# A change to a kernel

A Trainium2 kernel in raw Bass. Each change is traced through the code before it is run; then its result is given, and at the end why.

## The inputs

From the reference program:

~~~python
D_MODEL = 1024
BATCH = 1
SEQ = 2048
DEPTH = 1
DEC_BATCH = 8
DEC_SEQ = 8
PAST_LEN = 8192
PAGE_SIZE = 128
HEAD_DIM = 64
H_A = 8
Q_LORA = 384
KV_LORA = 256
QK_NOPE = 64
QK_ROPE = 32
V_HEAD = 64
H_B = 4
DILATED_PATTERNS = ((128, 1), (512, 4), (2048, 16))
WIN_MAX = 2048
ROT_DIM = HEAD_DIM // 4
H_C = 4
N_MEM = 256
MIX_A = H_A * V_HEAD
MIX_B = H_B * HEAD_DIM
MIX_C = H_C * HEAD_DIM
MIX_WIDTH = MIX_A + MIX_B + MIX_C
ROPE_THETA = 500000.0
EPS = 1e-6
Q_BLOCK = 128
ATT_SCALE = HEAD_DIM ** -0.5
MLA_SCALE = (QK_NOPE + QK_ROPE) ** -0.5
PROJ_SIZES = (Q_LORA, KV_LORA, QK_ROPE, MIX_B, MIX_B, MIX_B, MIX_C, MIX_WIDTH)
D_PROJ = sum(PROJ_SIZES)
SPLIT_POINTS = tuple(int(c) for c in np.cumsum(PROJ_SIZES)[:-1])
kernel_name = 'hymba_mla_dilated_memxattn_decode_step'
_drawn_inputs = setup_inputs
def setup_inputs(seed: int = 0) -> dict:
    key = jax.random.key(seed)
    ks = jax.random.split(key, 21)
    n_pages = PAST_LEN // PAGE_SIZE
    n_used = DEC_BATCH * n_pages
    n_pool = n_used + n_used // 4
    buf_len = min(WIN_MAX, PAST_LEN)
    def normal(k, shape, scale=1.0):
        return jax.random.normal(k, shape, jnp.float32) * scale
    def gain(k, n):
        return 1.0 + normal(k, (DEPTH, n), 0.01)
    page_table = jax.random.permutation(ks[5], n_pool)[:n_used].reshape(DEC_BATCH, n_pages).astype(jnp.int32)
    return {
        'x_prompt': normal(ks[0], (BATCH, SEQ, D_MODEL)),
        'x_sample': normal(ks[1], (DEC_BATCH, DEC_SEQ, D_MODEL)),
        'mem_prompt': normal(ks[2], (BATCH, N_MEM, D_MODEL)),
        'cache_ckv': normal(ks[3], (DEPTH, n_pool, PAGE_SIZE, KV_LORA)),
        'cache_krope': normal(ks[4], (DEPTH, n_pool, PAGE_SIZE, QK_ROPE)),
        'page_table': page_table,
        'cache_win_k': normal(ks[6], (DEPTH, DEC_BATCH, buf_len, H_B, HEAD_DIM)),
        'cache_win_v': normal(ks[7], (DEPTH, DEC_BATCH, buf_len, H_B, HEAD_DIM)),
        'cache_mem_k': normal(ks[8], (DEPTH, DEC_BATCH, N_MEM, H_C, HEAD_DIM)),
        'cache_mem_v': normal(ks[9], (DEPTH, DEC_BATCH, N_MEM, H_C, HEAD_DIM)),
        'norm_in': gain(ks[10], D_MODEL),
        'w_in': normal(ks[11], (DEPTH, D_MODEL, D_PROJ), D_MODEL ** -0.5),
        'q_a_norm': gain(ks[12], Q_LORA),
        'w_uq': normal(ks[13], (DEPTH, Q_LORA, H_A, QK_NOPE + QK_ROPE), Q_LORA ** -0.5),
        'kv_a_norm': gain(ks[14], KV_LORA),
        'w_uk': normal(ks[15], (DEPTH, KV_LORA, H_A, QK_NOPE), KV_LORA ** -0.5),
        'w_uv': normal(ks[16], (DEPTH, KV_LORA, H_A, V_HEAD), KV_LORA ** -0.5),
        'mem_norm': gain(ks[17], D_MODEL),
        'w_mem_kv': normal(ks[18], (DEPTH, D_MODEL, 2 * MIX_C), D_MODEL ** -0.5),
        'w_out': normal(ks[19], (DEPTH, MIX_WIDTH, D_MODEL), MIX_WIDTH ** -0.5),
        'norm_final': 1.0 + normal(ks[20], (D_MODEL,), 0.01),
    }
def setup_inputs(seed=0):
    import zlib
    import numpy as np
    out = dict(_drawn_inputs(seed))
    spreads = {}
    factors = {'cache_ckv': 7.248,
     'cache_krope': 8.0,
     'norm_in': 5.728,
     'q_a_norm': 8.0,
     'kv_a_norm': 5.792,
     'mem_norm': 5.769,
     'norm_final': 5.872}
    for name, (base, spread) in spreads.items():
        noise = np.random.default_rng([zlib.crc32(name.encode()), seed]).standard_normal(out[name].shape)
        drawn = base * np.exp(spread * noise) if base else spread * noise
        out[name] = jnp.asarray(drawn.astype(out[name].dtype))
    for name, factor in factors.items():
        out[name] = (out[name] * factor).astype(out[name].dtype)
    return out
~~~

## The kernel

This version passes the check below. Parts that the changes do not touch are left out, as marked.

~~~python
from collections import namedtuple
from contextlib import ExitStack
import math
import numpy as np
import concourse.bass as bass
from concourse import mybir
F32 = mybir.dt.float32
F32R = mybir.dt.float32r
I32 = mybir.dt.int32
ALU = mybir.AluOpType
ACT = mybir.ActivationFunctionType
AXX = mybir.AxisListType.X
AXY = mybir.AxisListType.XY
P = 128
D = 1024
DK = D // P
SEQ = 2048
NT_PROMPT = SEQ // P
# ... lines 19 to 22 left out
H_A, NOPE, ROPE, VH = 8, 64, 32, 64
QL, KVL = 384, 256
H_B, H_C, HD = 4, 4, 64
# ... lines 26 to 43 left out
FB_CQ, FB_CKV, FB_QC, FB_QB, FB_KB, FB_KR, FB_N = 0, 3, 5, 7, 9, 11, 12
FEATURES = FB_KR * P + ROPE
FEATURE_STORES = 4
Programs = namedtuple("Programs", "sync gpsimd tensor scalar vector")
Projected = namedtuple("Projected", "x_first mem_stored featT_stored")
WindowHooks = namedtuple("WindowHooks", "wait_stored")
FirstUnit = namedtuple("FirstUnit", "load load_third cast cast_third split split_third")
# ... lines 51 to 79 left out
def input_projection(nc, io, in_rms, mkT, mv, x_raw, ident, zero, owner, kept):
    RAW = 3
    with ExitStack() as stack:
# ... lines 83 to 91 left out
        rows = b.sb("rows", [P, 2, D])
# ... lines 93 to 97 left out
        cq, ckv, qc, kr = (feats[:, :, f * P:f * P + n] for f, n in ((FB_CQ, QL), (FB_CKV, KVL), (FB_QC, 256), (FB_KR, ROPE)))
# ... lines 99 to 141 left out
        def _(sp):
# ... lines 143 to 149 left out
            def load_x(n, u):
                sp.wait_ge(x_low, n + 1)
                sp.dma_start(x_raw[:, u, :, :], io["xT"].rearrange("(k p) t -> p k t", p=P)[:, :, bass.ds(n * P, P)]).then_inc(x_loaded[u], 16)
            def load(n, u):
                sp.wait_ge(rope_done, n + 1)
                sp.dma_start(rot[:, u, :], io["rot"][bass.ds(n * P, P), :]).then_inc(rot_loaded[u], 16)
                sp.wait_ge(rows_used, n + 1)
                sp.dma_start(rows[:, u, :], io["x"][bass.ds(n * P, P), :]).then_inc(rows_loaded[u], 16)
# ... lines 158 to 168 left out
            for k in range(2, DK):
# ... lines 170 to 172 left out
                if k == DK - 1:
                    sp.dma_start(kv_gain[:], io["kv_gain"].rearrange("(o n) -> o n", o=1).broadcast_to([P, KVL])).then_inc(consts, 16)
                    sp.dma_start(q_gain[:], io["q_gain"].rearrange("(o n) -> o n", o=1).broadcast_to([P, QL])).then_inc(consts, 16)
                    sp.dma_start(ident, io["ident"]).then_inc(consts, 16)
# ... lines 177 to 203 left out
        def _(pool):
            def store(n, u, again=True):
# ... lines 206 to 208 left out
                pool.dma_start(io["ckv_out"][t, :], ckv[:, u, :]).then_inc(stored, 16)
# ... lines 210 to 293 left out
        def _(dve):
# ... lines 295 to 305 left out
            def tile(n, k, u, acc_of, ahead=1, between=None):
# ... lines 307 to 324 left out
                dve.tensor_copy(in_rms[:, bass.ds(n, 1)], r[:, u, 0:1]).then_inc(r_done, 1)
                dve.wait_ge(staging_free, n + 1)
                dve.scalar_tensor_tensor(cq[:, u, :], acc_of[0][:, 0:QL], r[:, u, 1:2], q_gain[:], ALU.mult, ALU.mult).then_inc(dve_evac, 1)
                dve.scalar_tensor_tensor(ckv[:, u, :], acc_of[1][:, 0:KVL], r[:, u, 2:3], kv_gain[:], ALU.mult, ALU.mult).then_inc(dve_evac, 1)
# ... lines 329 to 377 left out
        def _(pe):
# ... lines 379 to 436 left out
            pe.wait_ge(rope_done, NT_PROMPT + 3)
            pe.wait_ge(act_evac, NT_PROMPT * NC + 2 * NC)
# ... lines 439 to 446 left out
class Host:
    CH, CW = 512, 256
    RAW = SEQ + 4 * CW
    KR = 8 * PAGE // P * ROPE
    EARLY, ITEMS_EARLY = 3, 2
    def __init__(self, b, zero, ident):
        self.buf, self.zero, self.ident = b.sb("buf", [P, self.RAW]), zero, ident
# ... lines 454 to 456 left out
        self.pages_loaded = [b.sem(f"page_loaded{l}") for l in range(2 * self.ITEMS_EARLY)]
        self.items_kr_loaded = [b.sem(f"item_kr_loaded{n}") for n in range(self.ITEMS_EARLY)]
        self.first_keys = b.sem("first_keys")
# ... lines 460 to 463 left out
class LatentWeights:
    CH = 512
# ... lines 466 to 488 left out
def prompt_windows_and_memory(nc, io, mkT, mv, x_raw, projected, ahead, host, owner):
    REC = 256 + 2 * H_B
    NBUF, NREC, NPROBS, PART = 4, 6, 3, SEQ // 4
# ... lines 492 to 521 left out
    with ExitStack() as stack:
# ... lines 523 to 529 left out
        ident = host.ident
# ... lines 531 to 537 left out
        outT = b.sb("outT", [P, 2, 2, P])
        scores = b.ps("scores", [P, 2, 2, H_B // 2, 2 * P])
        turned = b.ps("turned", [P, 2, H_B, 2, HD])
# ... lines 541 to 544 left out
        turned_done, turned_act, turned_dve, out_done, out_kept_act, out_kept_dve = (
            b.sem(n) for n in ("turned_done", "turned_act", "turned_dve", "out_done", "out_kept_act", "out_kept_dve"))
# ... lines 547 to 615 left out
        def gpsimd(pool):
# ... lines 617 to 657 left out
            EARLY = 6
# ... lines 659 to 670 left out
        def tensor(pe, product):
# ... lines 672 to 697 left out
            def turn(g):
                n, u = blocks_of(g), g % 2
                pe.wait_ge(turned_act, g)
                pe.wait_ge(turned_dve, g)
# ... lines 702 to 708 left out
            def value(g):
# ... lines 710 to 712 left out
                pe.wait_ge(turned_dve, g + 1)
# ... lines 714 to 718 left out
                for k in range(2):
                    for j in range(2 - n, 2):
                        for h in (2 * k, 2 * k + 1):
                            val = mv[:, j, h * HD:(h + 1) * HD] if seg == "mem" else v_tile[:, (g - NT_PROMPT) % NBUF, j, h * HD:(h + 1) * HD]
# ... lines 723 to 748 left out
        def scalar(act):
# ... lines 750 to 756 left out
            def keep_turned(g):
# ... lines 758 to 761 left out
                act.activation(probsT[:, u, :, 2 - n:, 0:HD], turned[:, 0, :, 2 - n:, :], ACT.Copy).then_inc(turned_act, 1)
            def keep_out_rows(g):
                if out_on_act[g]:
                    keep_out(act, g)
                    act.activation(outT[:, g % 2, :, :], outs[:, 0:2, :], ACT.Copy).then_inc(out_kept_act, 1)
# ... lines 767 to 773 left out
        def vector(dve):
# ... lines 775 to 789 left out
            def keep_turned(g):
# ... lines 791 to 794 left out
                dve.tensor_copy(probsT[:, u, :, 2 - n:, HD:], turned[:, 1, :, 2 - n:, :]).then_inc(turned_dve, 1)
            def keep_out_rows(g):
                if not out_on_act[g]:
                    keep_out(dve, g)
                    dve.tensor_copy(outT[:, g % 2, :, :], outs[:, 0:2, :]).then_inc(out_kept_dve, 1)
            def result(g):
                r, u = g % NREC, g % 2
                if SLOTS[g][0] == "mem":
# ... lines 803 to 807 left out
                    dve.tensor_tensor(rec[:, r, 0:256].rearrange("p (h d) -> p h d", d=HD), back[:, 0:256].rearrange("p (h d) -> p h d", d=HD),
                                      total[:, u, :].rearrange("p (h o) -> p h o", o=1).broadcast_to([P, H_B, HD]), ALU.mult).then_inc(result_done, 1)
# ... lines 810 to 823 left out
        return WindowHooks(wait_stored), Programs(sync, gpsimd, tensor, scalar, vector)
class SampleState:
    def __init__(self, b):
        rows = H_A * DEC_T
# ... lines 828 to 833 left out
        self.half_rows_of = b.sb("half_rows_of", [P, 2 * Host.ITEMS_EARLY], I32, padded=False)
# ... lines 835 to 841 left out
class PromptState:
    CH = 512
    def __init__(self, b):
        self.val = b.sb("val", [P, NT_PROMPT, H_A, VH])
# ... lines 846 to 859 left out
def prompt_latent_projections(nc, io, prompt, sample, ahead, host, owner):
    CH = 512
# ... lines 862 to 873 left out
    with ExitStack() as stack:
# ... lines 875 to 880 left out
        val, q_nope, q_rope, k_nope = prompt.val, prompt.q_nope, prompt.q_rope, prompt.k_nope
# ... lines 882 to 897 left out
        ident = host.ident
# ... lines 899 to 913 left out
        kr_loaded, kr_high, kr_low = b.sem("kr_loaded"), prompt.kr_high, prompt.kr_low
# ... lines 915 to 930 left out
        def sync(sp, before, first):
# ... lines 932 to 941 left out
            for c in range(NCK):
# ... lines 943 to 953 left out
                if c == 1:
                    sp.wait_ge(share_link, 6)
                    sp.dma_start(io["shares"].rearrange("(w p) c -> p w c", p=P), ahead.stat[:].rearrange("p w g c -> p w (g c)")).then_inc(ahead.shares_stored, 16)
                    for j in range(PG):
                        lanes = slice(P // PG * j, P // PG * (j + 1))
                        sp.dma_start(pages[lanes, 0:N_PAGES - PG + 1], io["pages"][:, j:N_PAGES - PG + 1 + j].broadcast_to([P // PG, N_PAGES - PG + 1])).then_inc(paged, 16)
# ... lines 960 to 1088 left out
        def scalar(act, first):
# ... lines 1090 to 1113 left out
            for c in range(NCK):
                for i in range(PER):
# ... lines 1116 to 1126 left out
                    if i < OUTS_V:
                        act.activation(val[:, c * 4 + i, :, :].rearrange("p h n -> p (h n)"), src, ACT.Copy).then_inc(act_kept, 1)
# ... lines 1129 to 1143 left out
        def vector(dve, first):
# ... lines 1145 to 1187 left out
            for c in range(NCK):
                if c == NCK - 1:
# ... lines 1190 to 1192 left out
                    link(dve.tensor_scalar(sample.rows_of[:], pages[:].rearrange("p (g j) -> p g j", j=PG)[:, :, 0], float(PAGE // M_ROWS), lane_row[:, 0:1], ALU.mult, ALU.add), laned, 3)
                    halves = sample.half_rows_of[:].rearrange("p (n i) -> p n i", i=2)
                    for i in range(2):
                        dve.tensor_scalar(halves[:, :, i], sample.rows_of[:, 0:host.ITEMS_EARLY], 2.0, float(i), ALU.mult, ALU.add)
                cols = slice(c * CH, (c + 1) * CH)
                for i in range(PER):
# ... lines 1199 to 1210 left out
                    if i < OUTS_V:
                        dve.tensor_copy(val[:, c * 4 + i, :, :].rearrange("p h n -> p (h n)"), src).then_inc(dve_kept, 1)
# ... lines 1213 to 1237 left out
            first.split_third(dve)
            dve.wait_ge(roped, 2 * NCK)
        return product, Programs(sync, gpsimd, tensor, scalar, vector)
def prompt_latent_attention(nc, io, prompt, sample, host, owner):
    QB = 2
    CW = QB * P
    CH = 512
    NI = SEQ // CW
    UNITS = [(m, i) for m in range(H_A // 2) for i in (range(NI) if m % 2 == 0 else reversed(range(NI)))]
    NU = len(UNITS)
    def key_blocks(i, j):
        return QB * i + j + 1
# ... lines 1250 to 1253 left out
    STEPS_OF_SCORES = [(u, j, c) for u, (m, i) in enumerate(UNITS) for j in range(QB) for c in range(chunks(i, j))]
    SCORES = [(u, j, c, s) for u, j, c in STEPS_OF_SCORES for s in range(2)]
    PAIRS = [i + 1 for m, i in UNITS]
# ... lines 1257 to 1259 left out
    unit_end = [first_of.get(u + 1, len(STEPS_OF_SCORES)) for u in range(NU)]
    score_at = {entry: n for n, entry in enumerate(SCORES)}
    rows_of_chunks = [(u, j) for u, (m, i) in enumerate(UNITS) for j in range(QB) if chunks(i, j) > 1]
    row_of_chunks = {row: n for n, row in enumerate(rows_of_chunks)}
    def groups(u):
        return -(-PAIRS[u] // 2)
    GROUPS = [(u, list(range(2 * g, min(2 * g + 2, PAIRS[u])))) for u in range(NU) for g in range(groups(u))]
    slots_of = [sum(2 * groups(v) for v in range(u)) for u in range(NU + 1)]
    SCORED_AHEAD = 2
    def scored_by(t):
        for u in range(NU):
# ... lines 1271 to 1276 left out
    def order():
# ... lines 1278 to 1285 left out
        for n in range(len(GROUPS) + 1):
# ... lines 1287 to 1289 left out
            for what in PLACES[max(len(turns), len(values))][min(end - k, 4)]:
# ... lines 1291 to 1297 left out
                elif what == "v" and values:
                    u, p = values.pop(0)
                    yield ("value", u, p)
                    if p == PAIRS[u] - 1:
# ... lines 1302 to 1307 left out
    pair_at = {(u, p): sum(PAIRS[:u]) + p for u in range(NU) for p in range(PAIRS[u])}
    def turns_until(r):
        return sum(what == "turn" for what, u, p in ring[:r])
    def last_turn(u):
        return ring_at["turn", u, PAIRS[u] - 1]
    with ExitStack() as stack:
# ... lines 1314 to 1316 left out
        probs = b.sb("probs", [P, 2, 2 * QB, SEQ])
        with ExitStack() as until_last_heads:
            even = Buffers(nc, until_last_heads, "mla", owner=owner)
            even_k_hi, even_k_lo = (even.sb(n, [P, SEQ], F32R) for n in ("even_k_hi", "even_k_lo"))
# ... lines 1321 to 1326 stand in the diff
        k_hi, k_lo = (even_k_hi, odd_k_hi), (even_k_lo, odd_k_lo)
        val, kr_parts = prompt.val, prompt.kr_parts
        turned_into = [half[:].rearrange("p (a b) t -> p a b t", a=2)[:, a, :, :] for half in (prompt.k_nope, prompt.q_nope) for a in range(2)]
        RING = len(turned_into)
        outT = b.sb("outT", [P, 2, CW])
        out = b.sb("out", [P, 2, QB, 2, VH])
        mask = b.sb("mask", [P, CH])
        zero = host.zero
        ident = host.ident
        NR = 8 * QB * 2
# ... lines 1337 to 1340 left out
        inv = b.sb("inv", [P, NR])
        scores = b.ps("scores", [P, 3, CH])
        turned = b.ps("turned", [P, 2, 2, CH])
# ... lines 1344 to 1350 left out
        ring_done, turned_act, turned_dve, pv_done, out_kept, inverted = (
            b.sem(n) for n in ("ring_done", "turned_act", "turned_dve", "pv_done", "out_kept", "inverted"))
# ... lines 1353 to 1357 left out
        def load_first(sp):
# ... lines 1359 to 1365 left out
        def load_third(sp):
# ... lines 1367 to 1369 left out
            sp.wait_ge(prompt.k_stored, 48)
# ... lines 1371 to 1382 left out
        def cast_first(act):
            act.wait_ge(host.first_loaded, 48)
            act.wait_ge(prompt.projected, LAT_KEYS)
# ... lines 1386 to 1389 left out
        def cast_third(act):
            cast_first_k(act, 2)
        def split_first(dve):
# ... lines 1393 to 1398 left out
        def split_third(dve):
            split_first_k(dve, 2)
        def sync(sp):
            def load_q(u):
# ... lines 1403 to 1406 left out
                if u == 6:
                    sp.wait_ge(prompt.qn_stored, 16 * SEQ // CH)
                    sp.wait_ge(prompt.qr_last_stored, 64)
# ... lines 1410 to 1417 left out
            def store(u):
                m, i = UNITS[u]
                sp.wait_ge(turned_dve, ring_at["back", u, 0] + 1)
# ... lines 1421 to 1423 left out
            sp.wait_ge(prompt.k_stored, 16 * SEQ // CH)
            sp.dma_start(k_raw[:, 3 * CH:], io["mla_k"][0:P, 3 * CH:]).then_inc(first_k_loaded[3], 16)
            for what, a, p in STEPS:
                if what == "score" and STEPS_OF_SCORES[a][1:] == (0, 0):
                    u = STEPS_OF_SCORES[a][0] + 2
                    if 3 < u < NU:
# ... lines 1430 to 1434 left out
            for s in range(2):
                sp.wait_ge(stored[s], 16 * (NU // 2))
        def gpsimd(pool, given_back):
            pool.wait_ge(host.mask_loaded, 16)
            pool.tensor_copy(mask[:], host.mask_ahead).then_inc(masks, 1)
            def split_q(u):
                v = u % QBUF
                if u == 1:
                    pool.wait_ge(host.second_loaded, 32)
                    pool.wait_ge(prompt.projected, LAT_KEYS)
                else:
                    pool.wait_ge(q_loaded[u % 2], 32 * (u // 2))
                if u == 2:
                    pool.wait_ge(prompt.projected, LAT_ALL)
# ... lines 1449 to 1464 left out
            for u in range(1, NU):
# ... lines 1466 to 1470 left out
                if u % NI in (5, 6) and u // NI + 1 < H_A // 2:
                    for c in (0, 1) if u % NI == 5 else (2, 3):
                        split_k(u // NI + 1, c)
# ... lines 1474 to 1479 stand in the diff
            pool.wait_ge(scores_done, 2 * unit_end[NI * (H_A // 2 - 1) - 1])
            for l in range(1, host.EARLY):
                pool.indirect_dma_start(pages_ahead[:, l - 1, :], None, ckv_rows, rows[l]).then_inc(host.pages_loaded[l], 16)
# ... lines 1483 to 1488 stand in the diff
                m, i = UNITS[u]
                if j == 0 and c == 0:
                    if u == 0:
# ... lines 1492 to 1512 left out
            def slot_free(r):
                if r >= 2:
                    pe.wait_ge(turned_act, turns_until(r - 1))
                    pe.wait_ge(turned_dve, r - 1)
            def turn(u, p):
                i = UNITS[u][1]
                r = ring_at["turn", u, p]
                pe.wait_ge(exp_done, 2 * QB * (u + 1))
                slot_free(r)
                for kb in range(2):
                    at = 2 * p + kb
                    for w in range(2 * QB):
                        s, j = divmod(w, QB)
# ... lines 1526 to 1530 left out
                        for lane in range(2):
                            rows = slice(64 * lane, 64 * lane + 64)
                            mm = pe.transpose(turned[:, r % 2, lane, (kb * 2 * QB + w) * 64:(kb * 2 * QB + w + 1) * 64],
                                              probs[rows, u % 2, w, src * P:(src + 1) * P], ident[rows, rows])
                mm.then_inc(ring_done, 1)
            def value(u, p):
                m, i = UNITS[u]
                g, r = pair_at[u, p], ring_at["turn", u, p]
                pe.wait_ge(turned_act, turns_until(r + 1))
                pe.wait_ge(turned_dve, r + 1)
                if p == 0 and u:
                    pe.wait_ge(out_kept, u)
                for kb in range(2):
                    at = 2 * p + kb
                    q0 = max(0, at - QB * i) * P
                    for s in range(2):
                        mm = pe.matmul(outs[64 * s:64 * s + 64, q0:CW], val[:, at, 2 * m + s, :],
                                       turned_into[g % RING][:, kb, s * CW + q0:(s + 1) * CW], start=at == 0, stop=at == 2 * PAIRS[u] - 1)
                mm.then_inc(pv_done, 1)
            def back(u):
                r = ring_at["back", u, 0]
# ... lines 1552 to 1558 stand in the diff
                    score(a)
                elif what == "turn":
                    turn(a, p)
                elif what == "value":
# ... lines 1563 to 1565 left out
        def kept_lanes(u, p, lane):
            g, r = pair_at[u, p], ring_at["turn", u, p]
            dst = turned_into[g % RING].rearrange("p b (j l) -> p (b j) l", l=P)[:, :, 64 * lane:64 * lane + 64]
            return dst, turned[:, r % 2, lane, :].rearrange("p (m l) -> p m l", l=64)
        def scalar(act):
            def exponentials(u, j, s):
                at, w = ((u * QB + j) * 2 + s) % NR, s * QB + j
# ... lines 1573 to 1578 left out
            def keep_turned(u, p):
                g, r = pair_at[u, p], ring_at["turn", u, p]
                act.wait_ge(ring_done, r + 1)
                if g == 0:
                    act.wait_ge(prompt.k_stored, 16 * SEQ // CH)
                if g == 2:
                    act.wait_ge(prompt.qn_stored, 16 * SEQ // CH)
                if g >= RING:
                    act.wait_ge(pv_done, g - RING + 1)
                dst, src = kept_lanes(u, p, 0)
                act.activation(dst, src, ACT.Copy).then_inc(turned_act, 1)
            def keep_out(u):
                act.wait_ge(pv_done, pair_at[u, PAIRS[u] - 1] + 1)
                if u >= 2:
                    act.wait_ge(ring_done, ring_at["back", u - 2, 0] + 1)
                act.activation(outT[:, u % 2, :], outs[:, 0:CW], ACT.Copy).then_inc(out_kept, 1)
            waiting = []
            for what, a, p in STEPS:
# ... lines 1597 to 1610 left out
                elif what == "value" and p == PAIRS[a] - 1:
                    keep_out(a)
        def vector(dve):
            def keep_scores(n):
                u, j, c, s = SCORES[n]
                i = UNITS[u][1]
                at, w, wide = ((u * QB + j) * 2 + s) % NR, s * QB + j, width(u, j, c)
# ... lines 1618 to 1621 left out
                add = mask[:, CH - wide:] if last else zero.broadcast_to([P, CH])
# ... lines 1623 to 1628 left out
            def keep_turned(u, p):
                g, r = pair_at[u, p], ring_at["turn", u, p]
                dve.wait_ge(ring_done, r + 1)
                if g == 0:
                    dve.wait_ge(prompt.k_stored, 16 * SEQ // CH)
                if g == 2:
                    dve.wait_ge(prompt.qn_stored, 16 * SEQ // CH)
                if g >= RING:
                    dve.wait_ge(pv_done, g - RING + 1)
                dst, src = kept_lanes(u, p, 1)
                dve.tensor_copy(dst, src).then_inc(turned_dve, 1)
            def finish(u):
                r, rows = ring_at["back", u, 0], slice(2 * QB * u % NR, 2 * QB * u % NR + 2 * QB)
                dve.wait_ge(exp_done, 2 * QB * (u + 1))
                dve.reciprocal(inv[:, rows], total[:, rows]).then_inc(inverted, 1)
                dve.wait_ge(inverted, u + 1)
# ... lines 1645 to 1653 stand in the diff
                    dve.wait_ge(ring_done, last_turn(NU - 5) + 1)
                    dve.wait_ge(ring_done, last_turn(NU - 3) + 1)
                if k < 4:
                    src = pages_ahead[:, 0, :] if l else host.page
                    dve.wait_ge(host.pages_loaded[l], 16)
                    dve.transpose(first_keys[:, l, half, KEYS_AT:], src[:, half * KEYS_AT:(half + 1) * KEYS_AT]).then_inc(host.first_keys, 1)
                else:
                    dve.wait_ge(host.items_kr_loaded[0], 16)
                    dve.transpose(first_keys[:, half, 0, KR_AT:KEYS_AT], host.pages_kr[half]).then_inc(host.first_keys, 1)
            dve.wait_ge(masks, 1)
            pieces = 0
            for what, a, p in STEPS:
# ... lines 1666 to 1671 left out
                elif what == "turn":
                    keep_turned(a, p)
                    if a >= NU - 2 and pieces < 6:
                        for k in range(pieces, pieces + 2):
                            turn_first_keys(k)
                        pieces += 2
                elif what == "back":
                    finish(a)
        return FirstUnit(load_first, load_third, cast_first, cast_third, split_first, split_third), (pages_ahead, first_keys), Programs(sync, gpsimd, tensor, scalar, vector)
class LateWeights:
    PAGES = 4
    def __init__(self, b, host):
        self.ckv = b.sb("ckv", [P, self.PAGES, 8, KVL])
        self.items = [self.ckv[:, i:i + 2, :, :].rearrange("p i m c -> p (i m) c") for i in range(0, self.PAGES, 2)]
        self.pairs = [self.ckv[:, i, :, :].rearrange("p (k m) c -> p k (m c)", k=2) for i in range(self.PAGES)]
# ... lines 1687 to 1690 left out
        self.junk, self.y, self.rows = spare[:, D:], self.raw[0], self.pairs[1]
        self.blocks, self.mixed = self.raw[4], self.raw[5].rearrange("p (b c j t) -> p b c j t", b=4, c=2, t=UNIT)
        self.mix = host.buf[:, SEQ:SEQ + D]
        with b.nc.sbuf_tensor("late_turned", [P, 2, 2, D], F32, side=b.side) as turned:
            self.turned = turned[:].rearrange("p i h d -> p i (h d)").rearrange("p i (m c) -> p i m c", c=KVL)
        self.x_hi, self.x_lo = (b.sb(n, [P, DK, P], F32R) for n in ("x_hi", "x_lo"))
        self.wg_hi, self.wg_lo = (b.sb(n, [P, D], F32R) for n in ("wg_hi", "wg_lo"))
        self.sample_mix = self.junk[0:NS, 0:MIX_A]
        self.gate_loaded = [b.sem(f"gate_loaded{i}") for i in range(4)]
        self.x_loaded, self.w_low = b.sem("x_loaded"), b.sem("w_low")
        self.x_high, self.x_low, self.gained, self.w_high, self.mix_stored = (b.sem(n) for n in ("x_high", "x_low", "gained", "w_high", "mix_stored"))
def sample_attention(nc, io, sample, late, host, ahead, stack, memory, owner):
    pages_ahead, first_keys = ahead
    GK = 8 * PAGE
    NG = PAST // GK
    NP = DEC_B * NG
    NPAIR, PER_SAMPLE = NP // 2, NG // 2
    Q = H_A * DEC_T
    W = H_B * DEC_T
# ... lines 1710 to 1714 left out
    M = GK // P
    HALF = M // 2
# ... lines 1717 to 1726 left out
    rows_of = sample.rows_of
    ident = host.ident
    ident2 = b.sb("ident2", [P, Q])
    w_v = [sample.q_rot[:], sample.q_lat[:].rearrange("p r s q -> p (r s) q")[:, 0:H_A, :]]
    shared = b.sb("shared", [P, DEC_B, Q])
    latT = b.sb("latT", [P, 2, H_A, NS])
    krT = b.sb("krT", [P, 2, 2, M * ROPE])
    keysT = b.sb("keysT", [P, 2, M, KVL])
    turned = [late.turned, keysT[:]]
# ... lines 1736 to 1743 left out
    pT = b.sb("pT", [P, 2, M, Q])
    probs = b.sb("probs", [P, M, P])
# ... lines 1746 to 1760 left out
    more = b.sb("more", [P, 2, 2 * M, KVL])
    kr = b.sb("kr", [P, ITEMS, 2 * M * ROPE])
# ... lines 1763 to 1767 left out
    q_quad, q_rot, nb, total, acc = sample.q_quad, sample.q_rot, sample.nb, sample.total, sample.acc
# ... lines 1769 to 1778 left out
    q_loaded = sample.q_loaded
    k_turned, scores_done, max_done, biased, exp_done, shrunk, p_done, pT_kept, pv_done, acc_done = (
        b.sem(n) for n in ("k_turned", "scores_done", "max_done", "biased", "exp_done", "shrunk", "p_done", "pT_kept", "pv_done", "acc_done"))
# ... lines 1782 to 1791 left out
    CONSTS, EARLY, ITEMS_EARLY = 4, host.EARLY, host.ITEMS_EARLY
    def page_at(l):
        by_row = lambda page: page.rearrange("p (m c) -> p m c", c=KVL)
        if l == 0:
            return by_row(host.page)
        if l < EARLY:
            return by_row(pages_ahead[:, l - 1, :])
        if l < 2 * ITEMS_EARLY:
            return late.ckv[:, l - 1, :, :]
        n, i = divmod(l, 2)
        return items[n % ITEMS][:, i * M:(i + 1) * M, :]
    loads_of = lambda n: 32 * ((n - ITEMS_EARLY) // ITEMS + 1)
    LAST_EARLY = NP - 2 * ITEMS
    PAST_LINKS, WIN_LINKS = 9, 13
    K_LOADS, V_LOADS = (DEC_T + 2) * 16, (DEC_T + 3) * 16
    rider_before = lambda n: RIDES.get(n - 1)
    def kr_at(l):
        n, i = divmod(l, 2)
        return kr[:, n % ITEMS, i * M * ROPE:(i + 1) * M * ROPE] if n >= ITEMS_EARLY else host.pages_kr[l]
    def sync(sp, output):
# ... lines 1812 to 1818 left out
        def load_window(s):
# ... lines 1820 to 1822 left out
            else:
                sp.wait_ge(pv_done, EARLY)
# ... lines 1825 to 1840 left out
        for h in range(2):
            sp.dma_start(ident2[h * Q:(h + 1) * Q, :], io["ident"][h * Q:(h + 1) * Q, h * Q:(h + 1) * Q]).then_inc(consts, 16)
            sp.dma_start(swap[h * Q:(h + 1) * Q, :], io["ident"][(1 - h) * Q:(2 - h) * Q, :]).then_inc(consts, 16)
        sp.dma_start(late.gain[:], io["in_gain"]).then_inc(late.gate_loaded[0], 16)
        load_window(0)
        for s in range(1, DEC_B):
            load_window(s)
            if s + 1 < DEC_B:
                sp.wait_ge(scores_done, PER_SAMPLE * s)
                sample.load_queries(sp, io, s + 1)
# ... lines 1851 to 1855 left out
        for i in range(4):
            sp.wait_ge(pv_done, LAST_EARLY + i + 1)
# ... lines 1858 to 1872 left out
        eng.wait_ge(win_dve, DEC_B)
        eng.wait_ge(win_valued, 2 * DEC_B)
    def wait_all_used(eng):
# ... lines 1876 to 1887 stand in the diff
            if before >= ITEMS_EARLY:
                pool.wait_ge(k_turned, 6 * before)
            pool.indirect_dma_start(kr[:, u, :], None, kr_rows, rows).then_inc(item_loaded[u], 16)
# ... lines 1891 to 1897 stand in the diff
        pool.memset(ways, 1.0).then_inc(ways_set, 1)
        pool.memset(ways_mask[:], 0.0).then_inc(ways_set, 1)
        pool.wait_ge(k_turned, 6)
# ... lines 1901 to 1914 left out
        pool.tensor_tensor(first, first, late.gain[:, 0:1].broadcast_to([P, D]), ALU.mult).then_inc(late.gained, 1)
# ... lines 1916 to 1927 left out
    def keys_at(n, h):
        if n == 0:
            return first_keys[:, :, h, SEQ // 2:].rearrange("p i (m c) -> p i m c", c=KVL)
        return turned[n % 2][:, :, h * HALF:(h + 1) * HALF, :]
    def rotary_at(n, h):
        if n == 0:
            return first_keys[:, :, 0, SEQ // 2 - host.KR + h * P:SEQ // 2 - host.KR + (h + 1) * P]
# ... lines 1935 to 1940 left out
    def tensor(pe, output):
# ... lines 1942 to 1961 left out
        def wait_for_keys(n, s):
# ... lines 1963 to 1971 left out
            else:
                pe.wait_ge(host.first_keys, 6)
        def turn_probs(n):
# ... lines 1975 to 1979 left out
            for j in range(M):
                for h in range(2):
                    mm = pe.transpose(by_block[:, h, j, :], probs[h * Q:(h + 1) * Q, j, :], ident[h * Q:(h + 1) * Q, h * Q:(h + 1) * Q])
            mm.then_inc(p_done, 1)
        def value(n, lo, hi):
# ... lines 1985 to 1990 left out
            for at in range(lo, hi):
                i, j = divmod(at, HALF)
                for h in range(2):
                    mm = pe.matmul(outs[h * Q:(h + 1) * Q, 0:KVL], pT[:, h, at, :], page_at(2 * n + i)[:, h * HALF + j, :],
                                   start=at == 0, stop=at == M - 1)
                if j == HALF - 1:
                    mm.then_inc(pv_done, 1)
        def turn_rows(s, k):
# ... lines 1999 to 2004 left out
            for c in range(2):
                for m in range(tiles):
                    for r in range(2):
                        lanes = slice(r * Q, (r + 1) * Q)
                        mm = pe.transpose(scores[:, 2 * c + r, m * Q:(m + 1) * Q], k_rows[lanes, first + m, c * P:(c + 1) * P], ident[lanes, lanes])
# ... lines 2010 to 2076 left out
        for n in range(NPAIR):
# ... lines 2078 to 2094 left out
            if s is None and n:
                value(n - 1, 2, M)
# ... lines 2097 to 2104 left out
            if n in RIDES:
                turn_rows(RIDES[n], 0)
                value(n, 0, M)
# ... lines 2108 to 2110 left out
        value(NPAIR - 1, 0, M)
# ... lines 2112 to 2124 left out
        for h in range(H_A):
            for c in range(2):
                mm = pe.matmul(outs[0:NS, h * VH:(h + 1) * VH], latT[:, c, h, :], w_v[c][:, h, :], start=c == 0, stop=c == 1)
# ... lines 2128 to 2132 left out
    def scalar(act, output):
# ... lines 2134 to 2139 left out
        def keep_probs(n):
            act.wait_ge(p_done, n + 1)
            if n:
                act.wait_ge(pv_done, 2 * n)
# ... lines 2144 to 2166 left out
        for n in range(NPAIR):
# ... lines 2168 to 2178 left out
                act.activation(fall[:, :, 0:LAST], fall[:, :, 0:LAST], ACT.Exp, scale=-1.0).then_inc(fin_exp, 1)
            exponentials(n)
            keep_probs(n)
# ... lines 2182 to 2188 stand in the diff
                scale_rows(range(0, 4))
            if n == LEFT + 2:
                scale_rows(range(4, 8))
# ... lines 2192 to 2198 left out
    def vector(dve, output):
# ... lines 2200 to 2202 left out
        def turn_keys(l, k):
            if k == 0:
                if l >= 2 * ITEMS_EARLY:
                    dve.wait_ge(item_loaded[l // 2 % ITEMS], loads_of(l // 2))
                else:
                    dve.wait_ge(host.pages_loaded[l], 16)
# ... lines 2209 to 2211 left out
            if k < 2:
                some = slice(k * HALF, (k + 1) * HALF)
                dve.transpose(turned[l // 2 % 2][:, l % 2, some, :].rearrange("p m c -> p (m c)"), page_at(l)[:, some, :].rearrange("p m c -> p (m c)")).then_inc(k_turned, 1)
            else:
                dve.transpose(krT[:, l // 2 % 2, l % 2, :], kr_at(l)).then_inc(k_turned, 1)
        def maxima(n):
            s, g = divmod(n, PER_SAMPLE)
            u = n % 2
            dve.wait_ge(scores_done, n + 1)
            link(dve.tensor_reduce(gmax[:, u:u + 1], scores[:, :, 0:2 * P], AXY, ALU.max), max_done, n + 1)
            dve.tensor_scalar(nb[:, s, g + 1:g + 2], gmax[:, u:u + 1], -MLA_SCALE, nb[:, s, g:g + 1], ALU.mult, ALU.min).then_inc(biased, 1)
# ... lines 2223 to 2236 left out
        def accumulate(n):
            s = n // PER_SAMPLE
            dve.wait_ge(pv_done, 2 * n + 2)
# ... lines 2240 to 2247 left out
        def window_queries():
            dve.wait_ge(q_zero, 1)
            dve.wait_ge(win_consts, 64)
            for at, src in ((0, qbT), (W, qcT)):
                for c in range(2):
                    dve.tensor_tensor(q_side[:, c, :, at:at + W].rearrange("p s (h t) -> p s h t", t=DEC_T),
                                      src[:, c, :].rearrange("p (s o t) -> p s o t", o=1, t=DEC_T).broadcast_to([P, DEC_B, H_B, DEC_T]),
                                      own_head[:, c * H_B:(c + 1) * H_B].rearrange("p (o h u) -> p o h u", o=1, u=1).broadcast_to([P, DEC_B, H_B, DEC_T]),
# ... lines 2256 to 2281 left out
        def past_shares(some, across, k):
# ... lines 2283 to 2290 left out
            dve.tensor_tensor(shared[:, some, :], ident2[:].rearrange("p (o q) -> p o q", o=1).broadcast_to([P, count, Q]),
                              share[:, some].rearrange("p (s o) -> p s o", o=1).broadcast_to([P, count, Q]), ALU.mult).then_inc(fin_link, 1)
# ... lines 2293 to 2300 left out
        def window_shares():
# ... lines 2302 to 2308 left out
            dve.tensor_tensor(w_win[:], w_win[:], den_win[:].rearrange("q (o s) -> q o s", o=1).broadcast_to([W, 3, DEC_B]), ALU.mult).then_inc(win_link, 1)
# ... lines 2310 to 2314 left out
            link(dve.scalar_tensor_tensor(mine, moved[:, s, 0:KVL], w_win[:, 1, s:s + 1], mine, ALU.mult, ALU.add), win_link, 14 + s)
            dve.scalar_tensor_tensor(mine, acc_win[0:W, 1, s, 0:KVL], w_win[:, 2, s:s + 1], mine, ALU.mult, ALU.add).then_inc(win_dve, 1)
        for n in range(NPAIR):
            s = rider_before(n)
# ... lines 2319 to 2326 stand in the diff
                if s is not None:
                    maxima_of_rows(s, 1)
                turn_keys(2 * n + 3, 0)
                turn_keys(2 * n + 3, 1)
                turn_keys(2 * n + 3, 2)
            else:
                for at in range(0, 4):
                    combine(at)
# ... lines 2335 to 2350 stand in the diff
                past_falls(slice(0, LAST), other, 0)
                window_shares()
            if n == LEFT + 2:
                past_shares(slice(0, LAST), other, 0)
# ... lines 2355 to 2383 left out
    return SampleHooks(keysT[:].rearrange("p u (a m) c -> p (u a) (m c)", a=2), store_heads, wait_rows_used, wait_all_used), Programs(sync, gpsimd, tensor, scalar, vector)
def output_projection(nc, io, in_rms, late, host, samples, stack, owner):
# ... lines 2386 to 2390 left out
    ident = host.ident
    pats = b.sb("pats", [P, 2, 256])
    x_raw, junk, out, rows = late.x, late.junk, late.y, late.rows
# ... lines 2394 to 2448 left out
        rows = io["w_out"].rearrange(split_feature, q=4, f=UNIT)[k]
# ... lines 2450 to 2454 left out
    def sync(sp):
        def load_x(n):
            sp.wait_ge(x_low, n + 1)
            sp.dma_start(x_raw, io["xT"].rearrange("(k p) t -> p k t", p=P)[:, :, bass.ds(n * P, P)]).then_inc(x_loaded, 16)
        def load(n, u, first=False):
            t = bass.ds(n * P, P)
            sp.wait_ge(gated_done, n + 1)
            if isinstance(n, int) and n == NT_PROMPT:
# ... lines 2463 to 2480 left out
        sp.dma_start(f_gain[:], io["final_gain"].rearrange("(o n) -> o n", o=1).broadcast_to([P, D])).then_inc(consts, 16)
# ... lines 2482 to 2500 left out
    def gpsimd(pool):
# ... lines 2502 to 2511 left out
        def store(n):
            pool.wait_ge(normed, n + 3)
            pool.dma_start(io["y_out"][bass.ds(n * P, P), :], out).then_inc(stored, 16)
# ... lines 2515 to 2590 left out
    def vector(dve):
# ... lines 2592 to 2602 left out
        def split_x(n, u):
            dve.wait_ge(x_high, n + 1)
            dve.tensor_tensor(x_lo[:], x_raw, x_hi[:].bitcast(F32), ALU.subtract)
            dve.tensor_copy(rms[:, u:u + 1], in_rms[:, bass.ds(n, 1)]).then_inc(x_low, 1)
# ... lines 2607 to 2729 left out
def program(nc, io):
    with ExitStack() as stack:
# ... lines 2732 to 2736 left out
        with ExitStack() as memory_stack:
# ... lines 2738 to 2743 left out
            ident = top.sb("ident", [P, P])[:]
            projected = input_projection(nc, io, in_rms, mkT, mv, x_raw, ident, kept[:, NT:], projecting, early)
            host = Host(top, kept[:, NT:], ident)
            sample = SampleState(Buffers(nc, sample_stack, "sample", side="right", owner=keep))
            ahead = LatentWeights(Buffers(nc, ahead_stack, "ahead", side="right", owner=early), host)
            stored, windows = prompt_windows_and_memory(nc, io, mkT, mv, x_raw, projected, ahead, host, early)
        with ExitStack() as prompt_stack:
            b = Buffers(nc, prompt_stack, "prompt", owner=keep)
            prompt = PromptState(b)
# ... lines 2753 to 2782 left out
        late = LateWeights(Buffers(nc, stack.enter_context(ExitStack()), "late", owner=keep), host)
        memory = stack.enter_context(ExitStack())
# ... lines 2785 to 2809 left out
def angles(positions, half):
    inv = np.power(np.float32(500000.0), -np.arange(half, dtype=np.float32) / np.float32(half)).astype(np.float32)
    return (positions.astype(np.float32)[:, None] * inv[None, :]).astype(np.float32)
def window_multiplicity():
    rows = [16 * (16 * g + p % 16) + p // 16 for g in range(6) for p in range(P)] + list(range(1536, WIN + DEC_T))
    mult = np.zeros((DEC_T, len(rows)), np.float32)
# ... lines 2816 to 2826 left out
    mult = window_multiplicity()
# ... lines 2828 to 2839 left out
OUTS = {"y_out": (TOK, D), "ckv_out": (TOK, KVL), "kr_out": (TOK, ROPE), "wk_out": (TOK, 256), "wv_out": (TOK, 256),
        "mk_out": (NMEM, 256), "mv_out": (NMEM, 256)}
def kernel(x_prompt, x_sample, mem_prompt, cache_ckv, cache_krope, page_table, cache_win_k, cache_win_v,
# ... lines 2843 to 2855 left out
    data = {
        "x": x, "xT": x.T, "mem": f(mem_prompt)[0], "memT": f(mem_prompt)[0].T,
        "w_in": w[:, order], "w_gate": w[:, 1696:], "w_mem": f(w_mem_kv)[0], "w_out": f(w_out)[0],
        "in_gain": column(norm_in[0]), "mem_gain": column(mem_norm[0]),
        "q_gain": f(q_a_norm)[0], "kv_gain": f(kv_a_norm)[0], "final_gain": f(norm_final),
        "w_uq": uq, "w_uk": f(w_uk)[0].transpose(1, 0, 2), "w_uv": f(w_uv)[0].transpose(1, 0, 2),
# ... lines 2862 to 2869 left out
    arrays, io = {}, {}
# ... lines 2871 to 2873 left out
        io[name] = nc.dram_tensor(f"in_{name}", a.shape, mybir.dt.from_np(a.dtype), kind="ExternalInput").ap()
    for name, shape in OUTS.items():
        io[name] = nc.dram_tensor(name, shape, F32, kind="ExternalOutput").ap()
    for name, shape in SCRATCH.items():
        io[name] = nc.dram_tensor(name, shape, F32).ap()
    program(nc, io)
    res = run_bass_kernel_spmd(nc, [arrays], core_ids=[0]).results[0]
    y, ckv, kr, wk, wv, mk, mvo = (np.asarray(res[n]) for n in OUTS)
# ... lines 2882 to 2888 left out
~~~

## The check

Each version is built for the chip and then run in the instruction-level simulator with its race detector on. The run must end, and the outputs must be finite and agree with the reference within bounds. A version can fail by a data race, a semaphore race, a deadlock, NaN or inf, wrong values, a read of memory that it has not written, or a refusal by the build. The simulator fills memory that was never written with NaN and refuses most reads of bytes that still belong to an earlier tile.

## Change 1, to the kernel above

~~~diff
--- before.py
+++ after.py
@@ -1321,6 +1321,7 @@
         pages_ahead = b.sb("pages_ahead", [P, Host.EARLY - 1, SEQ])
         first_keys = probs[:, 1, :, :].rearrange("p (i h) t -> p i h t", i=2)
         KEYS_AT, KR_AT = SEQ // 2, SEQ // 2 - host.KR
+        FAR = NT_PROMPT // 2
         q_parts = b.sb("q_parts", [P, QBUF, 4, CW], F32R)
         odd_k_hi, odd_k_lo = (b.sb(n, [P, SEQ], F32R) for n in ("odd_k_hi", "odd_k_lo"))
         qn_hi, qn_lo, qr_hi, qr_lo = (q_parts[:, :, n, :] for n in range(4))
@@ -1474,6 +1475,7 @@
             ckv_rows = io["cache_ckv"].rearrange("n (r m) c -> (n r) (m c)", m=8 * PAGE // P)
             kr_rows = io["cache_kr"].rearrange("n (r m) d -> (n r) (m d)", m=16 * PAGE // P)
             rows = [bass.IndirectOffsetOnAxis(ap=sample.half_rows_of[:, l:l + 1], axis=0) for l in range(host.EARLY)]
+            last_rows = bass.IndirectOffsetOnAxis(ap=sample.half_rows_of[:, host.EARLY:host.EARLY + 1], axis=0)
             item_rows = [bass.IndirectOffsetOnAxis(ap=sample.rows_of[:, n:n + 1], axis=0) for n in range(host.ITEMS_EARLY)]
             pool.wait_ge(k_ready, 4 * (H_A // 2 - 1))
             pool.indirect_dma_start(host.page, None, ckv_rows, rows[0]).then_inc(host.pages_loaded[0], 16)
@@ -1483,6 +1485,10 @@
             pool.wait_ge(q_ready, 2 * (NU - 1))
             for n in range(host.ITEMS_EARLY):
                 pool.indirect_dma_start(host.items_kr[n], None, kr_rows, item_rows[n]).then_inc(host.items_kr_loaded[n], 16)
+            last_far = NU - 1 - FAR // (2 * QB)
+            pool.wait_ge(pv_done, pair_at[last_far, PAIRS[last_far] - 1] + 1)
+            far_values = val[:, FAR:FAR + 4, :, :].rearrange("p b h d -> p (b h d)")
+            pool.indirect_dma_start(far_values, None, ckv_rows, last_rows).then_inc(host.pages_loaded[host.EARLY], 16)
         def tensor(pe):
             def score(k):
                 u, j, c = STEPS_OF_SCORES[k]
@@ -1552,7 +1558,9 @@
                 pe.wait_ge(out_kept, u + 1)
                 slot_free(r)
                 for j in range(QB):
-                    mm = pe.transpose(turned[:, r % 2, 0, j * P:(j + 1) * P], outT[:, u % 2, j * P:(j + 1) * P], ident)
+                    for s in range(2):
+                        rows = slice(64 * s, 64 * s + 64)
+                        mm = pe.transpose(turned[:, r % 2, s, j * VH:(j + 1) * VH], outT[rows, u % 2, j * P:(j + 1) * P], ident[rows, rows])
                 mm.then_inc(ring_done, 1)
             for what, a, p in STEPS:
                 if what == "score":
@@ -1645,9 +1653,9 @@
                 dve.wait_ge(ring_done, r + 1)
                 if u >= 2:
                     dve.wait_ge(stored[u % 2], 16 * (u // 2))
-                dve.tensor_tensor(out[:, u % 2, :, :, :].rearrange("p j s d -> p (j s) d"),
-                                  turned[:, r % 2, 0, 0:QB * P].rearrange("p (w d) -> p w d", d=VH),
-                                  inv[:, rows].rearrange("p (w o) -> p w o", o=1).broadcast_to([P, 2 * QB, VH]), ALU.mult).then_inc(turned_dve, 1)
+                dve.tensor_tensor(out[:, u % 2, :, :, :].rearrange("p j s d -> p s j d"),
+                                  turned[:, r % 2, :, 0:QB * VH].rearrange("p s (j d) -> p s j d", d=VH),
+                                  inv[:, rows].rearrange("p (j s o) -> p s j o", s=2, o=1).broadcast_to([P, 2, QB, VH]), ALU.mult).then_inc(turned_dve, 1)
             def turn_first_keys(k):
                 l, half = divmod(k, 2)
                 if k == 0:
@@ -1876,12 +1884,8 @@
         eng.wait_ge(out_kept, 1)
         eng.wait_ge(win_stored, 16 * 2 * H_B)
     def gpsimd(pool):
-        half_rows = io["cache_ckv"].rearrange("n (r m) c -> (n r) (m c)", m=M)
         ckv_rows = io["cache_ckv"].rearrange("n (r m) c -> (n r) (m c)", m=2 * M)
         kr_rows = io["cache_kr"].rearrange("n (r m) d -> (n r) (m d)", m=2 * M)
-        def load_half(l):
-            rows = bass.IndirectOffsetOnAxis(ap=sample.half_rows_of[:, l:l + 1], axis=0)
-            pool.indirect_dma_start(page_at(l).rearrange("p m c -> p (m c)"), None, half_rows, rows).then_inc(host.pages_loaded[l], 16)
         def load_item(n):
             u, before = n % ITEMS, n - ITEMS
             rows = bass.IndirectOffsetOnAxis(ap=rows_of[:, n:n + 1], axis=0)
@@ -1891,7 +1895,6 @@
             if before >= 1:
                 pool.wait_ge(pv_done, 2 * before + 2)
             pool.indirect_dma_start(items[u].rearrange("p m c -> p (m c)"), None, ckv_rows, rows).then_inc(item_loaded[u], 16)
-        load_half(EARLY)
         for n in range(ITEMS_EARLY, ITEMS + 1):
             load_item(n)
         pool.wait_ge(scores_done, 1)
@@ -2182,7 +2185,7 @@
             if n in RIDES:
                 keep_keys(RIDES[n], 0)
                 keep_keys(RIDES[n], 1)
-            if n == 1:
+            if n == 2:
                 act.wait_ge(ways_link, 1)
                 act.activation(ways, ways, ACT.Ln).then_inc(ways_log, 1)
             if n == LEFT + 1:
@@ -2319,8 +2322,6 @@
             ahead = n + 1 < NPAIR
             if s is not None:
                 maxima_of_rows(s, 0)
-            if n == 0:
-                maxima(n)
             if ahead:
                 for k in range(3):
                     turn_keys(2 * n + 2, k)
@@ -2335,16 +2336,15 @@
                 keep_merged(0)
             if n == LEFT + 1:
                 window_falls()
-            if n:
-                maxima(n)
+            maxima(n)
             if s is not None:
                 accumulate_rows(s, 0)
                 accumulate_rows(s, 1)
             elif n:
                 accumulate(n - 1)
-            if n == 1:
+            if n == 2:
                 window_queries()
-            if n == 2:
+            if n == 3:
                 window_mask()
             if n == LEFT + 1:
                 keep_other()
~~~

### Trace

1. Hunks in order.
   - h1: adds `FAR = NT_PROMPT // 2`, which is 8.
   - h2: adds `last_rows`, column 3 of `half_rows_of`.
   - h3: the Pool waits on prompt `pv_done`, then gathers into `val[:, 8:12]` and increments `pages_loaded[3]`.
   - h4: `back` makes four 64-row transposes into both lanes of `turned`.
   - h5: `finish` reads both lanes with permuted access patterns.
   - h6 and h7: remove `half_rows`, `load_half` and its call.
   - h8: the ACT `Ln` of `ways` moves from n=1 to n=2.
   - h9 and h10: `maxima(0)` moves behind the turning of pair 1; `window_queries` moves to n=2 and `window_mask` to n=3.

2. h2, the index. `half_rows_of` is `[P, 2 * Host.ITEMS_EARLY]`, 4 columns, so column 3 exists. It is written by `halves[:, :, i]` with i=1 (columns 1 and 3), the same instruction that writes column 1, which the existing `rows[1]` uses. Whatever orders `rows[1]` orders this column too. The gather view has `m=8 * PAGE // P` = 8; the removed `half_rows` had `m=M`, and `M = GK // P` = 8. The same rows are fetched.

3. h3, the destination. `page_at(3)` is still `late.ckv[:, 2, :, :]`, but the DMA writes under the name `val`. Do the bytes coincide? `val` is `[P, 16, 8, 64]`: 512 floats per block, 32768 bytes per partition. `val[:, 8:12]` starts at float 4096 and is 2048 long. `ckv` is `[P, 4, 8, 256]`, also 32768 bytes, and `ckv[:, 2]` starts at 2 * 2048 = 4096 and is 2048 long. `val` is the first buffer printed in `PromptState`, `ckv` the first in `LateWeights`. Both Buffers name no side, and `late` is created after the `with ExitStack() as prompt_stack` block has closed. If both stacks start at one base, the bytes are identical. Lines 2753-2782 and the allocator are not printed; equal sizes and equal ordering fit one base. Such address sharing is already in use: `late.turned` is taken from a tensor whose `with` has ended and shares space with later buffers.

4. h3, the readers of the overwritten bytes. UNITS for m=3 run reversed: u=24..31 with i=7..0. `value(u, p)` reads `val[:, at]` with at up to 2i+1. Block 8 or above needs i ≥ 4, so u ≤ 27. `last_far` = 31 - 8 // 4 = 29, where i=2 and at ≤ 5. The wait is `pv_done` ≥ `pair_at[29, 2] + 1`. Every `value` increments once, on its last matmul; the Trainium skill's TensorE page says MATMULs complete in program order, so all reads by units 24..27 are done. The constant is two units later than needed, which is safe. Units 30 and 31 read only blocks 0..3. The earlier writers of `val`, in the projections, lie before those matmuls.

5. h3, can the Pool now hold up its own producers? Before this wait it has issued every `split_q`, `split_k`, `host.page`, pages 1 and 2, and both `items_kr` gathers. Of the Pool's gathers, DVE's `turn_first_keys` for k=0..5 waits only for `pages_loaded[0]`, `pages_loaded[1]` and `items_kr_loaded[0]`, all issued earlier. PE reaching the end of unit 29 therefore needs nothing behind the wait. No cycle.

6. h3, the semaphore. `pages_loaded` has 4 entries; index 3 gets its single +16 here, since `load_half(EARLY)` was its other source and is gone. The reader `turn_keys(3, 0)` waits `dve.wait_ge(host.pages_loaded[l], 16)`. A later overwrite of those bytes under the item rotation has `pool.wait_ge(pv_done, 2 * before + 2)`: for before=1 it is 4, meaning both halves of pair 1 are consumed. The item with before=0 has no such wait; the tail of `ckv` is consistent with belonging to the second late item, not the first. The list `items` is in unprinted lines.

7. h4, PE and PSUM. Operands: `outT[rows, ..., 128]` on 64 partitions, `ident[rows, rows]` 64x64, output `[128, 64]`. `turn` already uses exactly this form. `turned` is `[P, 2, 2, 512]`, so each lane is one 2 KiB bank. s=0 (row tile 0) writes lane 0, s=1 (row tile 64) writes lane 1. The Trainium skill's PSUM page warns that different row tiles must not write one bank at once; here each has its own. j=0 and j=1 take columns 0:64 and 64:128 of the lane.

8. h4, slot reuse: lane 1 is newly written by `back`. `slot_free(r)` waits `turned_act` ≥ `turns_until(r - 1)` and `turned_dve` ≥ r-1, which covers ring entries 0..r-2, both lanes. At r=2 that is entry 0; at r=3, entries 0 and 1. After `back`, the user at r+2 waits `turned_dve` ≥ r+1, and `finish` increments once. The increment on the fourth transpose covers the other three by PE order.

9. h5, values. For q row and head s, `turned[q, s, j*64+d]` = `outT[64s+d, j*128+q]`. `out` is `[P, 2, QB, 2, VH]`, viewed p s j d. `inv` entries lie at `((u * QB + j) * 2 + s) % NR`, so `(j s o)` is the right factoring. All three operands are `[P, 2, 2, 64]`. Three free dimensions are already used in `window_queries`; only one input is in PSUM, and the write is SBUF. `store` still waits `turned_dve`.

10. h6 and h7: `half_rows` and `load_half` have no other printed user in `gpsimd`. No wait is deleted with them.

11. h10, `maxima(0)` after `turn_keys(2..3)`. Can it deadlock? Those calls wait page loads already issued, and for pair 1 nothing that `maxima(0)` produces. Of the keys, PE needs only `host.first_keys` ≥ 6 for pair 0. No cycle. n ≥ 1 already had this order.

12. h10, a lost order. Formerly `maxima(0)`'s `dve.wait_ge(scores_done, n + 1)` put PE's reading of `first_keys` before DVE's first write of `keysT` and `krT[:, 1]`. Do those share bytes with `first_keys`, the upper half of the attention's freed `probs`? The Pool waits `scores_done` ≥ 1 before its memsets, so some sharing there is conceivable. The addresses depend on unprinted allocations (1687-1690, 846-859, 1314-1316), and turn_keys lines 2209-2211 are unprinted. This stays open, not shown as a fault.

13. h8 to h10, window work. ACT's `Ln` shifts with `window_queries` (n=2), and `window_mask` (n=3) keeps one iteration behind. At n=2 DVE runs `maxima(2)` before `window_queries`, so ACT's exponentials can proceed to the `Ln`. First consumers are the riders. A window load waits `pv_done` ≥ EARLY = 3, reached inside `value(1, 2, M)` at PE n=2, so a ride before n=3 looks unlikely. A ride at n=3 is read by `maxima_of_rows` at n=4, after the mask. RIDES is unprinted.

14. Weighing. The gather, the split transposes and the permuted multiply close. The riskiest new access is the DMA into `val[:, FAR:FAR + 4]`, closed against its readers by the `pv_done` wait on `last_far` and towards its reader by `pages_loaded[3]`. Residual risk is a data race from the lost `scores_done` order on overlapping bytes, then a ride placed too early. The forecast is a pass.

Verdict before the run: it passes the check (chance of passing: 70 in 100).

### Result

The version read memory that it had not written, or went out of bounds.

~~~text
RuntimeError: Attempt to read data for sbuf tensor late_ckv (id: 134) accessed memory that's potentially conflicting with
  - prompt_val (line 60, 
~~~

## Why change 1 failed

Another version passed the same check. Against the failing version:

~~~diff
--- before.py
+++ after.py
@@ -1322,6 +1322,7 @@
         first_keys = probs[:, 1, :, :].rearrange("p (i h) t -> p i h t", i=2)
         KEYS_AT, KR_AT = SEQ // 2, SEQ // 2 - host.KR
         FAR = NT_PROMPT // 2
+        page_far = prompt.val[:, FAR:FAR + 4, :, :].rearrange("p b h d -> p (b h d)")
         q_parts = b.sb("q_parts", [P, QBUF, 4, CW], F32R)
         odd_k_hi, odd_k_lo = (b.sb(n, [P, SEQ], F32R) for n in ("odd_k_hi", "odd_k_lo"))
         qn_hi, qn_lo, qr_hi, qr_lo = (q_parts[:, :, n, :] for n in range(4))
@@ -1487,8 +1488,7 @@
                 pool.indirect_dma_start(host.items_kr[n], None, kr_rows, item_rows[n]).then_inc(host.items_kr_loaded[n], 16)
             last_far = NU - 1 - FAR // (2 * QB)
             pool.wait_ge(pv_done, pair_at[last_far, PAIRS[last_far] - 1] + 1)
-            far_values = val[:, FAR:FAR + 4, :, :].rearrange("p b h d -> p (b h d)")
-            pool.indirect_dma_start(far_values, None, ckv_rows, last_rows).then_inc(host.pages_loaded[host.EARLY], 16)
+            pool.indirect_dma_start(page_far, None, ckv_rows, last_rows).then_inc(host.pages_loaded[host.EARLY], 16)
         def tensor(pe):
             def score(k):
                 u, j, c = STEPS_OF_SCORES[k]
@@ -1685,7 +1685,7 @@
                         pieces += 2
                 elif what == "back":
                     finish(a)
-        return FirstUnit(load_first, load_third, cast_first, cast_third, split_first, split_third), (pages_ahead, first_keys), Programs(sync, gpsimd, tensor, scalar, vector)
+        return FirstUnit(load_first, load_third, cast_first, cast_third, split_first, split_third), (pages_ahead, first_keys, page_far), Programs(sync, gpsimd, tensor, scalar, vector)
 class LateWeights:
     PAGES = 4
     def __init__(self, b, host):
@@ -1708,7 +1708,7 @@
         self.x_loaded, self.w_low = b.sem("x_loaded"), b.sem("w_low")
         self.x_high, self.x_low, self.gained, self.w_high, self.mix_stored = (b.sem(n) for n in ("x_high", "x_low", "gained", "w_high", "mix_stored"))
 def sample_attention(nc, io, sample, late, host, ahead, stack, memory, owner):
-    pages_ahead, first_keys = ahead
+    pages_ahead, first_keys, page_far = ahead
     GK = 8 * PAGE
     NG = PAST // GK
     NP = DEC_B * NG
@@ -1805,7 +1805,7 @@
         if l < EARLY:
             return by_row(pages_ahead[:, l - 1, :])
         if l < 2 * ITEMS_EARLY:
-            return late.ckv[:, l - 1, :, :]
+            return by_row(page_far)
         n, i = divmod(l, 2)
         return items[n % ITEMS][:, i * M:(i + 1) * M, :]
     loads_of = lambda n: 32 * ((n - ITEMS_EARLY) // ITEMS + 1)
~~~

The gather writes page 3 under the name `val`: `far_values = val[:, FAR:FAR + 4, :, :]`. Its consumers in `sample_attention` reach the page through `page_at(3)`, which still returns `late.ckv[:, l - 1, :, :]`, that is `late.ckv[:, 2]`. With `load_half(EARLY)` deleted, no printed line writes that slice under the name `late_ckv` before `turn_keys(3, 0)` transposes it. The wait `dve.wait_ge(host.pages_loaded[l], 16)` is met by the new gather. The simulator, however, holds those bytes as `prompt_val`'s, and the read through `late_ckv` is refused. The message names both tensors; that the first refused read is this transpose is likely.

The deciding rule is the check's statement that it refuses most reads of bytes that still belong to an earlier tile.

The repair names the view `page_far`, returns it, unpacks it, and makes `page_at` return `by_row(page_far)`. Writer and reader then share one name. The gather's destination (offset 4096 floats in `val`, length 2048) and the semaphores stay as they were; only the tensor through which the readers reach the page changes, and the run then passes.

If `val` and `ckv` start at one base, a chip would read the right bytes. The message shows an overlap, not equal bases, so harm on a chip is unclear (not run).

The trace in hindsight. Step 3 went wrong. It set out the mismatch exactly ("the DMA writes under the name `val`", read as `late.ckv[:, 2, :, :]`) and then closed it by matching byte offsets. It assumed that an equal address suffices and did not apply the check's printed sentence about bytes that still belong to an earlier tile. Its support, that `late.turned` already shares space, does not help: as far as this refusal goes, sharing space is legal when the new name is written before it is read, and `turned[n % 2]` is the destination of `dve.transpose`. The diff removes the only printed write of `page_at(3)`, `load_half(EARLY)`, and leaves `page_at` unchanged; asking who writes `late.ckv[:, 2]` under that name before its first read would have shown the failure.

Step 6 counted the increments rightly, but a met wait does not make the name written. Step 14 therefore closed the riskiest access wrongly and ranked a data race as the residual risk. The passing version keeps the moved `maxima(0)`, so step 12's race did not occur there in the simulator; that settles nothing for a chip.

To carry over. When a prefetch is moved into an earlier phase's buffer because the addresses coincide, check that the reader uses the same tensor name as the writer; under this checker equal bytes and a met semaphore do not make most reads through another tensor legal.
